# A change to a kernel

A Trainium2 kernel in raw Bass. Each change is traced through the code before it is run; then its result is given, and at the end why.

## The inputs

From the reference program:

~~~python
D_MODEL = 2048
BATCH = 1
SEQ = 256
DEPTH = 2
DEC_BATCH = 1
DEC_SEQ = 32
PAST_LEN = 512
CHUNK = 64
Q_BLOCK = 128
HEAD_DIM = 128
N_HEADS = D_MODEL // HEAD_DIM
H_A = N_HEADS // 2
KV_A = max(H_A // 4, 1)
H_B = N_HEADS - H_A
H_C = N_HEADS // 2
H_D = N_HEADS - H_C
IDX_HEADS = 8
IDX_DIM = 64
TOPK_MAX = 256
T5_BUCKETS = 32
T5_MAX_DIST = 128
D_LEFT_CHUNKS = 8
D_BAND_LEFT = D_LEFT_CHUNKS * CHUNK
D_REL_CLIP = 128
D_FF = 4 * D_MODEL
MIX_WIDTH = N_HEADS * HEAD_DIM
EVEN_SIZES = (H_A * HEAD_DIM, KV_A * HEAD_DIM, KV_A * HEAD_DIM, IDX_HEADS * IDX_DIM, IDX_DIM, IDX_HEADS,
              H_B * HEAD_DIM, H_B * HEAD_DIM, H_B * HEAD_DIM, H_B)
ODD_SIZES = (H_C * HEAD_DIM, H_C * HEAD_DIM, H_C * HEAD_DIM, H_D * HEAD_DIM, H_D * HEAD_DIM, H_D * HEAD_DIM)
EVEN_WIDTH = sum(EVEN_SIZES)
ODD_WIDTH = sum(ODD_SIZES)
N_EVEN = (DEPTH + 1) // 2
N_ODD = DEPTH // 2
EPS = 1e-6
NEG_INF = -1e30
F32 = jnp.float32
kernel_name = "hybrid_streaming_encoder_step"
~~~

The reference program's inputs, by name, type and shape:

~~~text
x_prompt: float32 [1, 256, 2048]
x_sample: float32 [1, 32, 2048]
cache_a_k: float32 [1, 1, 512, 2, 128]
cache_a_v: float32 [1, 1, 512, 2, 128]
cache_a_kidx: float32 [1, 1, 512, 64]
cache_b_k: float32 [1, 1, 512, 8, 128]
cache_b_v: float32 [1, 1, 512, 8, 128]
cache_b_logf: float32 [1, 1, 512, 8]
cache_c_k: float32 [1, 1, 512, 8, 128]
cache_c_v: float32 [1, 1, 512, 8, 128]
cache_d_k: float32 [1, 1, 512, 8, 128]
cache_d_v: float32 [1, 1, 512, 8, 128]
attn_norm: float32 [2, 2048]
mlp_norm: float32 [2, 2048]
w_in_even: float32 [1, 2048, 5200]
w_out_even: float32 [1, 2048, 2048]
w_in_odd: float32 [1, 2048, 6144]
w_out_odd: float32 [1, 2048, 2048]
a_q_norm: float32 [1, 128]
a_k_norm: float32 [1, 128]
b_q_norm: float32 [1, 128]
b_k_norm: float32 [1, 128]
forget_bias: float32 [1, 8]
t5_bias: float32 [32, 8]
d_q_norm: float32 [1, 128]
d_k_norm: float32 [1, 128]
d_rel_bias: float32 [1, 257, 8]
w_up: float32 [2, 2048, 8192]
w_down: float32 [2, 8192, 2048]
~~~

## The kernel

This version passes the check below. Parts that the changes do not touch are left out, as marked.

~~~python
from contextlib import ExitStack
import numpy as np
import concourse.bass as bass
from concourse import mybir
ALU = mybir.AluOpType
ACT = mybir.ActivationFunctionType
AX = mybir.AxisListType
F32 = mybir.dt.float32
F32R = mybir.dt.float32r
P = 128
D = 2048
KT = D // P
TP, TS = 256, 32
T = TP + TS
L = 512 + TS
PAST = 512
H = 8
# ... lines 18 to 24 left out
TOP_P, TOP_S = min(256, TP // 4), min(256, L // 4)
CHUNK = 64
SCALE = HD ** -0.5
REL0 = L - 1
REL = REL0 + TP
GF = 2
CK = 4
CH = KT // CK
CW = CK * GF * P
QUARTERS = 4
IN_A, SMALL_G, IN_B, OUT_G, QG = 8, 1, 12, 8, 16
G_INA = 0
G_SMALL = G_INA + IN_A
G_INB = G_SMALL + SMALL_G
G_OUT0 = G_INB + IN_B
G_MLP0 = G_OUT0 + OUT_G
G_INC = G_MLP0 + QUARTERS * QG
G_IND = G_INC + IN_B
G_OUT1 = G_IND + IN_B
G_MLP1 = G_OUT1 + OUT_G
NG = G_MLP1 + QUARTERS * QG
E_OUT0, E_OUT1 = OUT_G, 2 * OUT_G
HALF_CH = CH // 2
PH = {
    "A": dict(nkv=KV_A, f0=0),
    "B": dict(nkv=H, f0=8),
    "C": dict(nkv=H, f0=0),
    "D": dict(nkv=H, f0=8),
# ... lines 53 to 65 stand in the diff
W_TIES = W_PICK + ROUNDS_P
W_PICK_S = [5, 6, 7, 8, 9, 10, 11, 31, 32, 33, 34, 35, 36, 37, 37, 38, 38]
assert len(W_PICK_S) == ROUNDS_S
W_TIES_S = W_PICK_S[-1] + 1
W_SPREAD = W_TIES_S + 3
HALVES = ((0, TP), (TP, P))
WIDE = TP + P
def jobs_at(ph, w, late_p=0, late_s=None):
    late_s = late_p if late_s is None else late_s
    return [n for n in range(JOBS) if START[ph][n] == w - (late_p if n < H else late_s)]
def norm_pairs_at(ph, w):
    if ph == "C":
        return []
    if ph == "A":
        return [w - W_NORM_A] if W_NORM_A <= w < W_NORM_A + 5 else []
    return [4 + 2 * w, 5 + 2 * w] if w < 2 else []
def early_pair_at(ph, w):
    return [w - W_EARLY[ph]] if W_EARLY[ph] <= w < W_EARLY[ph] + 4 else []
def early_v_at(ph, w):
    i = w - W_EARLY[ph] - 4
    return [2 * i, 2 * i + 1] if 0 <= i < 4 else []
def v_heads_at(ph, w):
    if ph == "A":
        return [w - W_V_A] if W_V_A <= w < W_V_A + KV_A else []
    return list(range(4 * w, 4 * w + 4)) if ph == "C" and w < 2 else []
def build(nc, ins, outs):
    with ExitStack() as ctx:
# ... lines 93 to 95 left out
        def sem(name):
            if name not in sems:
                sems[name] = ctx.enter_context(nc.semaphore(name))
            return sems[name]
# ... lines 100 to 118 left out
        ident = sb("ident", [P, P])
        ones = sb("ones", [P, P])
        upto = sb("upto", [P, P])
        fold = sb("fold", [P, TS])
        rep = sb("rep", [TS, P])
# ... lines 124 to 135 left out
        neg_cum = sb("neg_cum", [H, TP + L])
# ... lines 137 to 141 left out
        ps = ctx.enter_context(nc.psum_tensor("ps", [P, 8, 512], F32))
# ... lines 143 to 148 left out
        def q_tiles(ph, h, n=1):
# ... lines 150 to 153 left out
        def pair_squares(ph, i):
            return sqs_dq[i % 2] if ph == "D" and i >= 4 else sqs[i % 2]
        def v_tile(ph, h):
            return proj[:, 10 + h, :] if ph == "A" else proj[:, 16 + h, :] if ph == "C" else v_bd[:, h, :]
# ... lines 158 to 163 left out
        pt = [scr[:, 640 * i:640 * i + 640] for i in range(2)]
# ... lines 165 to 168 left out
        probs = [tmp[:, 544 * i:544 * i + 544] for i in range(2)]
        addend = [acc[:, 544 * i:544 * i + 544] for i in range(2)]
        v_new, k_past, v_past = {}, {}, {}
        for ph in PH:
            n = PH[ph]["nkv"]
            m = 2 if ph == "A" else 4
            at, k_at, v_at = {"A": (1280, 2048, 3072), "B": (4096, 1280, 7168), "C": (1280, 4352, 6400),
                              "D": (4096, 1280, 7168)}[ph]
            v_new[ph] = scr[:, at:at + 3 * n * HD].rearrange("p (b h d) -> p b h d", b=3, h=n)
            k_past[ph] = s3(k_at, m, PAST)
            v_past[ph] = scr[:, v_at:v_at + m * PAST].rearrange("p (b h d) -> p b h d", b=4, h=m)
        mask_b, mask_bs = scr[:, 9216:9216 + WIDE], scr[:, 9728:9728 + L]
        mask_d = scr[:, 9216:9216 + WIDE]
        ik_p, ik_s = s3(4096, 2, TP), s3(4608, 2, L)
        relu = [scr[:, 5696 + 544 * i:5696 + 544 * i + 544] for i in range(2)]
        score, work = s3(6784, 2, TP), s3(7296, 2, TP)
        score_s, work_s, equal_s = scr[0:TS, 7808:8352], scr[0:TS, 8352:8896], scr[0:TS, 7168:7168 + L]
        sel, sel_s = s3(8896, 2, TP), scr[:, 9408:9408 + L]
# ... lines 187 to 207 left out
        hid_at = {"A": 0, "B": JOBS, "mlp0": 2 * JOBS, "C": 2 * JOBS + 32, "D": 3 * JOBS + 32, "mlp1": 4 * JOBS + 32}
        stored_at = {"A": 3 * 16, "B": 3 * 16, "C": 2 * 16, "D": 2 * 16}
# ... lines 210 to 222 left out
        def _(pe):
# ... lines 224 to 227 left out
            def out_pair(base, lead, half, j, window=None):
                e = base + lead + OUT_G * half + j
                pe.wait_ge(evacuated, e - 1)
                for i in range(HALF_CH):
                    c = base * CH + (OUT_G * half + j) * HALF_CH + i
                    pe.wait_ge(low_ready, c + 1)
                    for k2 in range(CK):
                        k = 8 * half + CK * i + k2
                        high, low = HID(k)
                        for f in range(GF):
# ... lines 238 to 241 left out
                            pe.matmul(out, wh, low, start=False, stop=False)
# ... lines 243 to 252 left out
            def group(n, odd, moving, tiles=GF, rows=P, ready=None, apart=False, lead=0, window=None):
                if not isinstance(n, int) or n >= 2:
                    pe.wait_ge(evacuated, n - 1 + lead)
                for kk in range(CH):
# ... lines 257 to 259 left out
                    for k2 in range(CK):
                        k = kk * CK + k2
                        high, low = moving(k)
                        for f in range(tiles):
# ... lines 264 to 269 left out
                            pe.matmul(out_low, wh, low, start=k == 0 and apart, stop=False)
# ... lines 271 to 317 left out
            def norm_sums(ph, i):
# ... lines 319 to 324 left out
                elif i < 4:
                    b = 4
                    pe.wait_ge(sem("A_s_read" if ph == "B" else "C_s_read"), H if ph == "B" else JOBS)
# ... lines 328 to 336 left out
            def turn_v(ph, h):
# ... lines 338 to 340 left out
                elif ph in "BD":
                    b = 6 + h % 2
                    if h == 0:
                        pe.wait_ge(hid_low_ready, hid_at["A"] + H if ph == "B" else hid_at["C"] + JOBS)
                    if h >= 2:
                        pe.wait_ge(sem(ph + "_v_copied"), h - 1)
                else:
                    b = 4 + h % 4
                    if h >= 4:
                        pe.wait_ge(sem(ph + "_v_copied"), h - 3)
                    if ph == "C" and h == 4:
                        pe.wait_ge(evacuated, G_INC + E_OUT0 + IN_B)
                v = v_tile(ph, h)
                pe.transpose(ps[:, b, 0:128], v[:, 0:128], ident[:, :])
                pe.transpose(ps[:, b, 128:256], v[:, 128:256], ident[:, :])
                pe.transpose(ps[0:TS, b, 256:384], v[:, 256:288], ident[:, :]).then_inc(sem(ph + "_v_turned"), 1)
            def prelude(ph, w):
                for h in v_heads_at(ph, w):
                    turn_v(ph, h)
                for i in norm_pairs_at(ph, w):
                    norm_sums(ph, i)
            def early(ph, w):
                for i in early_pair_at(ph, w):
                    norm_sums(ph, i)
                for h in early_v_at(ph, w):
# ... lines 366 to 375 stand in the diff
                    b = 4 + n % 2
                    q, k = q_tiles(ph, n)[:, 0, :], k_tile(ph, n // REP if ph == "A" else n)
                    for (at, keys), queries in zip(HALVES, (q[:, P:TP], q[:, 0:P])):
                        last = pe.matmul(ps[:, b, at:at + keys], queries, k[:, 0:keys], start=True, stop=ph != "B")
                        if ph == "B":
                            last = pe.matmul(ps[:, b, at:at + keys], ident[0:H, n:n + 1].to_broadcast([H, P]),
                                             neg_cum[:, 0:keys], start=False, stop=True)
                else:
                    u = n - H
                    pe.wait_ge(sem(ph + "_s_read"), n)
                    if ph == "A" and n == H:
                        pe.wait_ge(sem("B_rsqrt"), 4)
                    pe.wait_ge(sem(ph + "_k_past"), 16 * (u + 1) if ph != "A" else 16)
                    for j in range(4):
                        h = 4 * u + j
                        q = q_tiles(ph, h)[:, 0, TP:T]
                        kp, kn = (k_past[ph][:, u, :], u) if ph == "A" else (k_past[ph][:, j, :], h)
                        pairs_ = [(q, kp, k_tile(ph, kn)[:, TP:T])]
                        if ph == "B":
                            pairs_.append((ident[0:H, h:h + 1].to_broadcast([H, TS]), neg_cum[:, TP:TP + PAST],
                                           neg_cum[:, TP + PAST:TP + L]))
                        for m, (lhs, past, new) in enumerate(pairs_):
                            flags = dict(start=m == 0, stop=m == len(pairs_) - 1)
# ... lines 399 to 411 stand in the diff
                    pe.transpose(ps[:, 6, 128:256], p[:, 0:128], ident[:, :])
# ... lines 413 to 427 stand in the diff
                    v = v_new[ph][:, :, n // REP if ph == "A" else n, :]
                    pe.matmul(ps[:, 7, 0:TP], v[:, 0, :], w[:, 0:TP], start=True, stop=False)
                    last = pe.matmul(ps[:, 7, P:TP], v[:, 1, :], w[:, TP:TP + P], start=False, stop=True)
                else:
                    u = n - H
                    pe.wait_ge(sem(ph + "_v_past"), 16 * (u + 1) if ph != "A" else 16)
                    if ph == "A":
                        for b in range(4):
                            pe.matmul(ps[:, 7, 0:P], v_past[ph][:, b, u, :], w[:, b * P:b * P + P],
                                      start=b == 0, stop=False)
                        last = pe.matmul(ps[:, 7, 0:P], v_new[ph][0:TS, 2, u, :], w[0:TS, PAST:PAST + P],
                                         start=False, stop=True)
                    else:
                        for j in range(4):
                            out = ps[:, 7, TS * j:TS * j + TS]
                            for b in range(4):
                                pe.matmul(out, v_past[ph][:, b, j, :], w[:, b * P + TS * j:b * P + TS * j + TS],
                                          start=b == 0, stop=False)
                            last = pe.matmul(out, v_new[ph][0:TS, 2, 4 * u + j, :],
# ... lines 447 to 459 stand in the diff
                pe.wait_ge(evacuated, G_SMALL + 1)
                pe.transpose(ps[:, 6, 0:SMALL], small[:, 0:P], ident[0:SMALL, 0:SMALL])
                pe.transpose(ps[:, 6, SMALL:2 * SMALL], small[:, P:TP], ident[0:SMALL, 0:SMALL])
                pe.transpose(ps[0:TS, 6, 2 * SMALL:3 * SMALL], small[:, TP:T], ident[0:SMALL, 0:SMALL])
                for j in range(4):
                    last = pe.matmul(ps[32 * j:32 * j + 32, 6, 3 * SMALL:3 * SMALL + 2], small[:, TP:T],
                                     ident[0:SMALL, IDX_D + j:IDX_D + j + 5:4], start=True, stop=True)
                last.then_inc(sem("A_iw_turned"), 1)
            def dots(x):
                i, m = x // 4, x % 4
                pe.wait_ge(sem("A_relu"), max(2, x + 1))
                pe.matmul(ps[:, 4 + x % 2, :], proj[:, 12 + m, i * P:i * P + P],
                          ik_p.rearrange("p a b -> p (a b)"), start=True, stop=True).then_inc(sem("A_dots"), 1)
            def sample_dots(u):
                if u == 0:
                    pe.wait_ge(sem("A_ik_set"), 1)
                    pe.wait_ge(sem("A_ik_moved"), 64)
                else:
                    pe.wait_ge(sem("A_relu"), u)
                for j in range(4):
                    h = 4 * u + j
                    q = proj[:, 12 + h // 2, TP:T]
                    pe.matmul(flat[32 * j:32 * j + 32, 2048:2048 + PAST], q, ik_s[:, h % 2, 0:PAST],
                              start=True, stop=True)
                    last = pe.matmul(flat[32 * j:32 * j + 32, 2048 + PAST:2048 + L], q, ik_s[:, h % 2, PAST:L],
                                     start=True, stop=True)
                last.then_inc(sem("A_dots"), 1)
            def fold_quads():
                pe.wait_ge(sem("A_iw_copied"), 1)
                for u in range(2):
                    pe.wait_ge(sem("A_weighted"), u + 1)
                    pe.matmul(flat[0:TS, 3072:3072 + PAST], fold[:, :], relu[u][:, 0:PAST], start=u == 0, stop=u == 1)
                    last = pe.matmul(flat[0:TS, 3072 + PAST:3072 + L], fold[:, :], relu[u][:, PAST:L],
                                     start=u == 0, stop=u == 1)
                last.then_inc(sem("A_scores_s"), 1)
            def spread():
                pe.wait_ge(sem("A_chosen"), 1)
                pe.wait_ge(sem("A_pt_copied"), H)
                pe.wait_ge(hid_low_ready, hid_at["A"] + H)
                pe.wait_ge(sem("B_v_copied"), H)
                pe.matmul(flat[:, 3072:3072 + PAST], rep[:, :], score_s[:, 0:PAST], start=True, stop=True)
                pe.matmul(flat[:, 3072 + PAST:3072 + L], rep[:, :], score_s[:, PAST:L], start=True, stop=True)\
                  .then_inc(sem("A_spread"), 1)
            def window_a(w):
                attend("A", w)
                prelude("A", w)
                early("B", w)
# ... lines 507 to 518 left out
            def window_b(w):
                prelude("B", w)
                attend("B", w)
            def window_c(w):
                prelude("C", w)
                for n in jobs_at("C", w, 3, 4):
                    values("C", n)
                for n in jobs_at("C", w, 3):
                    if n >= H:
                        later_rest(n)
                for n in jobs_at("C", w, 2):
                    later(n)
                for n in jobs_at("C", w):
                    sticks(n)
                early("D", w)
            def window_d(w):
                prelude("D", w)
                attend("D", w)
            def forget():
# ... lines 538 to 546 left out
                for j in range(4):
                    out = ps[32 * j:32 * j + 32, 4, 2 * H:2 * H + 2]
                    for b in range(4):
                        pe.matmul(out, ones[:, 0:TS], lf_past[:, b, j:j + 5:4], start=b == 0, stop=False)
                    pe.matmul(out, upto[0:TS, 0:TS], lf[0:TS, 2, j:j + 5:4], start=False, stop=True)
# ... lines 552 to 560 left out
                out = ps[0:H, 7, 0:TS]
                for a in range(4):
                    pe.matmul(out, lf_past[:, a, :], ones[:, 0:TS], start=a == 0, stop=False)
                pe.matmul(out, lf[0:TS, 2, :], upto[0:TS, 0:TS], start=False, stop=True).then_inc(sem("B_cum"), 1)
            def sticks(n):
# ... lines 566 to 575 left out
                else:
# ... lines 577 to 579 left out
                    for j in range(4):
                        q = proj[:, 4 * u + j, TP:T]
                        for b in range(4):
                            at = 2048 + b * P + TS * j
                            pe.matmul(flat[:, at:at + TS], k_past["C"][:, j, b * P:b * P + P], q, start=True, stop=True)
                    pe.matmul(flat[:, 2560:2560 + P], proj[:, 8, 0:P], proj[:, 4 * u:4 * u + 4, TP:T],
                              start=True, stop=True)
                    for j in range(4):
                        at = 2560 + TS * j
                        last = pe.matmul(flat[0:TS, at:at + TS], proj[:, 8 + 4 * u + j, TP:T],
# ... lines 590 to 617 left out
            phase_beside(G_INB, 0, window_a, WINDOWS["A"])
            out_half(G_OUT0, 0, 0, hid_at["A"] + JOBS, window_b, WINDOWS["B"])
            out_half(G_OUT0, 0, 1, hid_at["B"] + JOBS)
            mlp(G_MLP0, "mlp0", E_OUT0, 1)
            pairs(G_INC, IN_B, X, x_tiles(2), lead=E_OUT0, window=sum_after(2, 1))
            phase_beside(G_IND, E_OUT0, window_c, WINDOWS["C"])
            out_half(G_OUT1, E_OUT0, 0, hid_at["C"] + JOBS, window_d, WINDOWS["D"])
            out_half(G_OUT1, E_OUT0, 1, hid_at["D"] + JOBS)
            mlp(G_MLP1, "mlp1", E_OUT1, 3)
        @block.scalar
        def _(act):
# ... lines 629 to 638 left out
            def gain_high(i, j, n=None):
# ... lines 640 to 642 left out
                for f in (0, 1):
                    last = act.activation(x_high[:, bass.ds(j * 2 + f, 1), :], resid[:, bass.ds(j * 2 + f, 1), :],
                                          ACT.Copy, scale=gains[:, i, bass.ds(j * 2 + f, 1)])
# ... lines 646 to 676 left out
            def rsqrt(ph, i):
                act.wait_ge(sem(ph + "_sums"), i + 1)
                if i >= 2:
                    act.wait_ge(sem(ph + "_normed"), i - 1)
                b = 6 if ph == "A" else 4 if i < 4 else 4 + 2 * (i % 2)
                act.activation(rss[i % 2], ps[:, b:b + 2, 0:T], ACT.Ln, bias=eps[:, :], scale=1.0 / HD)\
                   .then_inc(sem(ph + "_ln"), 1)
                act.wait_ge(sem(ph + "_ln"), i + 1)
                act.activation(rss[i % 2], rss[i % 2], ACT.Exp, scale=-0.5).then_inc(sem(ph + "_rsqrt"), 1)
            def copy_v(ph, h):
                act.wait_ge(sem(ph + "_v_turned"), h + 1)
                b = 4 + h % 4 if ph == "C" else 6 + h % 2
                act.activation(v_new[ph][:, 0:2, h, :], ps[:, b, 0:256].rearrange("p (b d) -> p b d", b=2), ACT.Copy)
                act.activation(v_new[ph][0:TS, 2, h, :], ps[0:TS, b, 256:384], ACT.Copy)\
                   .then_inc(sem(ph + "_v_copied"), 1)
            def prelude(ph, w):
                for h in v_heads_at(ph, w):
                    copy_v(ph, h)
                for i in norm_pairs_at(ph, w):
                    rsqrt(ph, i)
            def early(ph, w):
                for i in early_pair_at(ph, w):
                    rsqrt(ph, i)
                for h in early_v_at(ph, w):
                    copy_v(ph, h)
            def exps(ph, n):
                act.wait_ge(sem(ph + "_logits"), n + 1)
                p, r = probs[n % 2], n % 2
                if n < H:
                    act.activation(p[:, 0:TP], p[:, 0:TP], ACT.Exp, bias=nmax[:, r, 0:1], accum_out=total[:, r, 0:1])
                    act.activation(p[:, TP:WIDE], p[:, TP:WIDE], ACT.Exp, bias=nmax[:, r, 1:2],
                                   accum_out=total[:, r, 1:2]).then_inc(sem(ph + "_exps"), 1)
                else:
                    act.activation(p[:, 0:L], p[:, 0:L], ACT.Exp, bias=nmax[:, r, 0:1], accum_out=total[:, r, 0:1])\
                       .then_inc(sem(ph + "_exps"), 1)
            def pt_copy(ph, n):
# ... lines 713 to 727 stand in the diff
                act.wait_ge(sem(ph + "_mixed"), n + 1)
                f0 = PH[ph]["f0"]
                if n < H:
                    act.activation(hid(True, f0 + n)[:, 0, 0:TP], ps[:, 7, 0:TP], ACT.Copy).then_inc(hid_high_ready, 1)
                else:
                    f = f0 + 4 * (n - H)
                    act.activation(hid(True, f, 4)[:, :, TP:T], ps[:, 7, 0:P].rearrange("p (j t) -> p j t", j=4),
                                   ACT.Copy).then_inc(hid_high_ready, 1)
            def attend(ph, w):
# ... lines 737 to 745 stand in the diff
                if x >= 2:
                    act.wait_ge(sem("A_weighted_p"), x - 1)
                else:
                    act.wait_ge(sem("A_scores_s"), 1)
                act.activation(relu[x % 2][:, 0:512], ps[:, 4 + x % 2, :], ACT.Relu).then_inc(sem("A_relu"), 1)
            def sample_relu(u):
                act.wait_ge(sem("A_dots"), 1 + u)
                act.activation(relu[u][:, 0:L], flat[:, 2048:2048 + L], ACT.Relu).then_inc(sem("A_relu"), 1)
            def forget():
                act.wait_ge(sem("B_bf"), 1)
                act.activation(lf_t[:, :, :], lf[:, :, :], ACT.Abs).then_inc(sem("B_lf_act"), 1)
                act.wait_ge(sem("B_lf_act"), 1)
                act.activation(lf_t[:, :, :], lf_t[:, :, :], ACT.Exp, scale=-1.0).then_inc(sem("B_lf_act"), 1)
                act.wait_ge(sem("B_lf_act"), 2)
                act.activation(lf_t[:, :, :], lf_t[:, :, :], ACT.Ln, bias=one[:, :]).then_inc(sem("B_lf_act"), 1)
            def before(ph):
                def run(w):
                    for n in jobs_at(ph, w, 1):
                        exps(ph, n)
                return run
            def window_a(w):
                prelude("A", w)
                if W_DOTS <= w < W_DOTS + 8:
# ... lines 769 to 774 left out
                early("B", w)
            def window_b(w):
                prelude("B", w)
                attend("B", w)
            def window_d(w):
                prelude("D", w)
                attend("D", w)
# ... lines 782 to 793 left out
            def weights_c(w):
                for n in jobs_at("C", w, 3, 4):
# ... lines 796 to 798 left out
            def window_c(w):
                prelude("C", w)
                for n in jobs_at("C", w, 3, 4):
                    mixed_high("C", n)
                for n in jobs_at("C", w):
                    softplus_part(n)
                early("D", w)
# ... lines 806 to 811 left out
            act.dma_start(ident[:, :], ins["c_ident"]).then_inc(consts, 16)
# ... lines 813 to 835 left out
            chunks_beside(G_INB, IN_WINDOWS, before("A"), window_a, WINDOWS["A"])
            chunks_beside(G_OUT0, OUT_WINDOWS, before("B"), window_b, WINDOWS["B"])
# ... lines 838 to 851 left out
            chunks_beside(G_IND, IN_WINDOWS, weights_c, window_c, WINDOWS["C"])
            chunks_beside(G_OUT1, OUT_WINDOWS, before("D"), window_d, WINDOWS["D"])
# ... lines 854 to 859 left out
        def _(dve):
# ... lines 861 to 865 left out
            def low(n, kk):
                dve.wait_ge(high_ready, n * CH + kk + 1)
                if not isinstance(n, int) or n * CH + kk >= 2:
                    dve.wait_ge(chunk_used, n * CH + (kk - 1))
                dve.tensor_tensor(w_low[:, kk % 2, :], raw[:, kk, :], w_high[:, kk % 2, :].bitcast(F32), ALU.subtract)\
                   .then_inc(low_ready, 1)
            def before(n, last=False, i_norm=None):
                low(n, 2)
                low(n, 3)
                if i_norm is not None:
                    norm(i_norm)
                if not last:
                    low(n + 1, 0)
                dve.wait_ge(chunk_used, (n + 1) * CH)
            rb = rinv[:, :].unsqueeze(1).to_broadcast([P, 2, T])
            def evac_in(n, odd, at, i_norm=None):
                before(n, i_norm=i_norm)
                dve.tensor_tensor(proj[:, bass.ds(at, 2), :], ps[:, 2 * odd:2 * odd + 2, 0:T], rb, ALU.mult)\
                   .then_inc(evacuated, 1)
                low(n + 1, 1)
            def evac_apart(n, odd, out, rows=P, first=False):
                if first:
                    low(1, 0)
                    dve.wait_ge(chunk_used, CH)
                    low(1, 1)
                    norm(0)
                else:
                    before(n)
                    low(n + 1, 1)
                tiles = out.shape[1]
                both = tmp2[0:rows, 0:tiles, :]
                dve.wait_ge(low_sums, n + 1)
                dve.tensor_tensor(both, ps[0:rows, 2 * odd:2 * odd + tiles, 0:T], both, ALU.add).then_inc(summed, 1)
                dve.wait_ge(summed, n + 1)
                dve.tensor_tensor(out, both, rinv[0:rows, :].unsqueeze(1).to_broadcast([rows, tiles, T]), ALU.mult)\
                   .then_inc(evacuated, 1)
            def evac_up(n, lead, odd, j, t, i_norm=None):
# ... lines 903 to 911 stand in the diff
                                  ALU.subtract).then_inc(hid_low_ready, 1)
            def HH(t):
                return t + HH_BASE[0]
            HH_BASE = [0]
            def evac_add(n, odd, j, last=False):
                before(n, last)
                r = resid[:, bass.ds(j * 2, 2), :]
                dve.tensor_tensor(r, r, ps[:, 2 * odd:2 * odd + 2, 0:T], ALU.add).then_inc(evacuated, 1)
                if not last:
                    low(n + 1, 1)
            def gain_low(i, j, x_at):
                dve.wait_ge(x_high_ready, x_at)
                for f in (0, 1):
                    last = dve.scalar_tensor_tensor(
                        x_low[:, bass.ds(j * 2 + f, 1), :], resid[:, bass.ds(j * 2 + f, 1), :],
                        gains[:, i, bass.ds(j * 2 + f, 1)], x_high[:, bass.ds(j * 2 + f, 1), :].bitcast(F32),
                        ALU.mult, ALU.subtract)
                last.then_inc(x_low_ready, 1)
            def norm(i):
                dve.wait_ge(ss_ready, i + 1)
                dve.tensor_scalar(mean_sq, ps[:, 6 if i == 0 else 4, 0:T], 1.0 / D, EPS, ALU.mult, ALU.add).then_inc(mean_ready, 1)
                dve.wait_ge(mean_ready, i + 1)
                dve.wait_ge(rinv_ready, i + 1)
# ... lines 935 to 943 left out
            def phase_beside(base, prev, window, windows):
                first, second = window
                for w in range(max(IN_WINDOWS, windows)):
                    first(w)
                    if w < IN_WINDOWS:
# ... lines 949 to 959 left out
                        low(c // CH, c % CH)
                    second(w)
            def out_chunk(base, lead, half, w):
# ... lines 963 to 969 left out
                low((c + 2) // CH, (c + 2) % CH)
            def out_beside(base, lead, window, windows):
                first, second = window
                for w in range(max(OUT_WINDOWS, windows)):
                    first(w)
                    if w < OUT_WINDOWS:
                        out_chunk(base, lead, 0, w)
                    second(w)
            def last_half(base, lead, i_norm):
                for j in range(OUT_G):
                    for i in range(HALF_CH):
                        out_chunk(base, lead, 1, HALF_CH * j + i)
                    dve.wait_ge(evacuated, base + lead + OUT_G + j + 1)
                    gain_low(i_norm, j, 8 * i_norm + j + 1)
            def prelude(ph, w, early=False):
                for i in (early_pair_at if early else norm_pairs_at)(ph, w):
                    if early and i == 0:
                        dve.wait_ge(evacuated, G_INB + 8 if ph == "B" else G_IND + E_OUT0 + 8)
                    dve.wait_ge(sem(ph + "_rsqrt"), i + 1)
                    g = {"A": 0, "B": 2, "D": 4}[ph] + (i >= 4 if ph == "A" else i < 4)
                    pair = norm_pair(ph, i)
                    dve.scalar_tensor_tensor(pair, pair, qk_gain[:, g:g + 1], rss[i % 2], ALU.mult, ALU.mult)\
                       .then_inc(sem(ph + "_normed"), 1)
            def logits(ph, n):
                dve.wait_ge(sem(ph + "_scored"), n + 1)
                if n >= 2:
                    dve.wait_ge(sem(ph + "_turned"), n - 1)
                p, r = probs[n % 2], n % 2
                if ph == "B":
                    if n == 0:
                        dve.wait_ge(sem("B_masks"), 32)
                    if n < H:
                        for i, (at, keys) in enumerate(HALVES):
                            last = dve.scalar_tensor_tensor(
                                p[:, at:at + keys], ps[:, 4 + n % 2, at:at + keys], cum_q[:, 1 - i, n:n + 1],
                                mask_b[:, at:at + keys], ALU.add, ALU.add)
                    else:
                        last = dve.scalar_tensor_tensor(p[:, 0:L], flat[:, 2048:2048 + L],
                                                        cum_qs[:, n - H:n - H + 1], mask_bs, ALU.add, ALU.add)
                else:
                    if ph == "A" or n < H:
                        dve.wait_ge(sem(ph + "_addend"), n + 1)
                    else:
                        dve.wait_ge(sem(f"{ph}_bias{n % 2}"), 16 * (n // 2 + 1))
                    if n < H:
                        last = dve.tensor_tensor(p[:, 0:WIDE], ps[:, 4 + n % 2, 0:WIDE], addend[n % 2][:, 0:WIDE], ALU.add)
                    else:
                        last = dve.tensor_tensor(p[:, 0:L], flat[:, 2048:2048 + L], addend[n % 2][:, 0:L], ALU.add)
                last.then_inc(sem(ph + "_s_read"), 1)
                dve.wait_ge(sem(ph + "_s_read"), n + 1)
                if n < H:
                    for i, (at, keys) in enumerate(HALVES):
                        last = dve.tensor_reduce(nmax[:, r, i:i + 1], p[:, at:at + keys], AX.X, ALU.max, negate=True)
                    last.then_inc(sem(ph + "_logits"), 1)
                else:
                    dve.tensor_reduce(nmax[:, r, 0:1], p[:, 0:L], AX.X, ALU.max, negate=True)\
                       .then_inc(sem(ph + "_logits"), 1)
            def normalize(ph, n):
                dve.wait_ge(sem(ph + "_exps"), n + 1)
                p, r = probs[n % 2], n % 2
                m = 2 if n < H else 1
                link(dve.reciprocal(inv[:, r, 0:m], total[:, r, 0:m]))
                if n < H:
                    dve.tensor_scalar(p[:, 0:TP], p[:, 0:TP], inv[:, r, 0:1], None, ALU.mult)
                    dve.tensor_scalar(p[:, TP:WIDE], p[:, TP:WIDE], inv[:, r, 1:2], None, ALU.mult)\
                       .then_inc(sem(ph + "_probs"), 1)
                else:
                    dve.tensor_scalar(p[:, 0:L], p[:, 0:L], inv[:, r, 0:1], None, ALU.mult)\
                       .then_inc(sem(ph + "_probs"), 1)
            def mixed_low(ph, n):
                dve.wait_ge(hid_high_ready, hid_at[ph] + n + 1)
                f0 = PH[ph]["f0"]
                if n < H:
                    dve.tensor_tensor(hid(False, f0 + n)[:, 0, 0:TP], ps[:, 7, 0:TP],
                                      hid(True, f0 + n)[:, 0, 0:TP].bitcast(F32),
                                      ALU.subtract).then_inc(hid_low_ready, 1)
                else:
                    f = f0 + 4 * (n - H)
                    dve.tensor_tensor(hid(False, f, 4)[:, :, TP:T], ps[:, 7, 0:P].rearrange("p (j t) -> p j t", j=4),
                                      hid(True, f, 4)[:, :, TP:T].bitcast(F32), ALU.subtract).then_inc(hid_low_ready, 1)
# ... lines 1050 to 1056 stand in the diff
                    for n in jobs_at(ph, w, 1):
                        normalize(ph, n)
                return run
            def pick_round(c, score_ap, work_ap, rows, r, rounds):
                t8 = top8[0:rows, c, :]
                link(dve.max(t8, score_ap if r == 0 else work_ap))
                if r < rounds - 1:
                    link(dve.match_replace(work_ap, t8, score_ap if r == 0 else work_ap, -3e38))
            def pick_ties(c, score_ap, work_ap, sel_ap, eq_ap, rows, keep, out01, step):
                last, missing = top8[0:rows, c, 7:8], need[0:rows, c:c + 1]
                if step == 0:
                    link(dve.tensor_scalar(sel_ap, score_ap, last, None, ALU.is_gt, ALU.add, accum_out=missing))
                    link(dve.tensor_scalar(missing, missing, -1.0, float(keep), ALU.mult, ALU.add))
                    link(dve.tensor_scalar(eq_ap, score_ap, last, None, ALU.is_equal))
                if step == 1:
                    link(dve.tensor_tensor_scan(work_ap, eq_ap, eq_ap, 0.0, ALU.add, ALU.max))
                if step == 2:
                    link(dve.scalar_tensor_tensor(eq_ap, work_ap, missing, eq_ap, ALU.is_le, ALU.mult))
                    return dve.tensor_tensor(out01, sel_ap, eq_ap, ALU.add)
            def weigh_dots(x):
                i, m = x // 4, x % 4
                if x == 0:
                    dve.wait_ge(sem("A_chunk_mask"), 16)
                dve.wait_ge(sem("A_relu"), 3 + x)
# ... lines 1081 to 1090 left out
            def weigh_sample(u):
                dve.wait_ge(sem("A_relu"), 1 + u)
                dve.tensor_scalar(relu[u][:, 0:L], relu[u][:, 0:L], iw_s[:, u:u + 1], None, ALU.mult)\
                   .then_inc(sem("A_weighted"), 1)
            def copy_iw():
                dve.wait_ge(sem("A_iw_turned"), 1)
                dve.tensor_copy(iwbf[:, 0:2, :], ps[:, 6, 0:2 * SMALL].rearrange("p (i c) -> p i c", i=2)[:, :, IDX_D:SMALL])
                dve.tensor_copy(iwbf[0:TS, 2, :], ps[0:TS, 6, 2 * SMALL + IDX_D:3 * SMALL])
# ... lines 1099 to 1109 left out
            def copy_cum():
# ... lines 1111 to 1114 left out
                dve.tensor_scalar(neg_cum[:, TP:TP + L], flat[0:H, 3072:3072 + L], -1.0, None, ALU.mult)\
                   .then_inc(sem("B_cum_copied"), 1)
                dve.wait_ge(sem("B_cum_copied"), 1)
            def window_a(w):
# ... lines 1119 to 1123 left out
                if w == W_FOLD:
                    dve.wait_ge(sem("A_scores_s"), 1)
                    dve.tensor_copy(score_s, flat[0:TS, 3072:3072 + L]).then_inc(sem("A_score_copied"), 1)
# ... lines 1127 to 1136 left out
                prelude("B", w, early=True)
# ... lines 1138 to 1149 left out
                for r in range(ROUNDS_S):
                    if W_PICK_S[r] == w:
                        pick_round(2, score_s, work_s, TS, r, ROUNDS_S)
                if W_TIES_S <= w < W_TIES_S + 3:
                    ins_ = pick_ties(2, score_s, work_s, sel_s[0:TS, :], equal_s, TS, TOP_S, score_s,
# ... lines 1155 to 1157 left out
                if w == W_SPREAD:
                    dve.wait_ge(sem("A_spread"), 1)
                    dve.tensor_scalar(sel_s, flat[:, 3072:3072 + L], -1.0, -NEG, ALU.add, ALU.mult)\
                       .then_inc(sem("A_sel_s"), 1)
            def window_b(w):
                prelude("B", w)
                attend("B", w)
            def window_d(w):
                prelude("D", w)
                attend("D", w)
            def keeps(n):
# ... lines 1169 to 1178 left out
                else:
                    dve.tensor_scalar(k[:, 0:PAST], y[:, 0:PAST], -1.0, None, ALU.mult)
                    dve.tensor_tensor(k[:, PAST:640].rearrange("p (j t) -> p j t", j=4),
                                      y[:, PAST:640].rearrange("p (j t) -> p j t", j=4),
                                      mask_cn.unsqueeze(1).to_broadcast([P, 4, TS]), ALU.mult)\
# ... lines 1184 to 1186 left out
            def log_weights(n):
# ... lines 1188 to 1193 left out
                else:
                    dve.wait_ge(sem("C_later"), H + 2 * (n - H) + 1)
                    dve.tensor_tensor(x[:, PAST:640], y[:, PAST:640], ps[:, 6, 0:P], ALU.add)\
                       .then_inc(sem("C_later_read"), 1)
            def log_weights_rest(n):
                x, y = xs[n % 2], ys[n % 2]
                dve.wait_ge(sem("C_later"), H + 2 * (n - H) + 2)
                dve.tensor_tensor(x[:, 0:PAST], y[:, 0:PAST], ps[:, 6, :], ALU.add).then_inc(sem("C_later_read"), 1)
            def clear_weights(w):
                for n in jobs_at("C", w, 3, 4):
# ... lines 1204 to 1208 left out
                    else:
                        xn = x[:, PAST:640].rearrange("p (j t) -> p j t", j=4)
                        dve.scalar_tensor_tensor(xn, xn, -1.0, mask_cn.unsqueeze(1).to_broadcast([P, 4, TS]),
                                                 ALU.mult, ALU.mult).then_inc(sem("C_weighted"), 1)
            def window_c(w):
                if w == 0:
                    scale_q()
                for n in jobs_at("C", w, 3, 4):
                    mixed_low("C", n)
                for n in jobs_at("C", w, 3):
                    if n >= H:
                        log_weights_rest(n)
                for n in jobs_at("C", w, 2):
                    log_weights(n)
                for n in jobs_at("C", w):
# ... lines 1224 to 1226 left out
                prelude("D", w, early=True)
# ... lines 1228 to 1235 left out
            for kk, j0, j1 in START_ORDER:
                low(0, kk)
# ... lines 1238 to 1258 left out
            dve.tensor_copy(ik_s[0:IDX_D, 0, PAST:L], small[0:IDX_D, TP:T]).then_inc(sem("A_ik_set"), 1)
# ... lines 1260 to 1262 left out
            phase_beside(G_INB, "A", (before_chunk("A"), window_a), WINDOWS["A"])
            dve.wait_ge(evacuated, G_INB + IN_B)
            out_beside(G_OUT0, 0, (before_chunk("B"), window_b), WINDOWS["B"])
# ... lines 1266 to 1282 left out
            phase_beside(G_IND, "C", (clear_weights, window_c), WINDOWS["C"])
            dve.wait_ge(evacuated, G_IND + E_OUT0 + IN_B)
            out_beside(G_OUT1, E_OUT0, (before_chunk("D"), window_d), WINDOWS["D"])
# ... lines 1286 to 1292 left out
        def _(pool):
# ... lines 1294 to 1315 left out
            def squares(ph, first, end):
                for i in range(first, end):
                    if ph in "BD" and i % 2 == 0:
                        lead = 0 if ph == "B" else E_OUT0
                        pool.wait_ge(evacuated, (G_INB if ph == "B" else G_IND) + lead + 4 + i + 2)
# ... lines 1321 to 1328 left out
            def bias(ph, n):
                if n >= 2:
                    pool.wait_ge(sem(ph + "_s_read"), n - 1)
                a, rows = (addend[n % 2][:, 0:WIDE], ins["bias_" + ph][n]) if n < H else \
                    (addend[n % 2][:, 0:L], ins[f"bias_{ph}_s"][n - H])
                pool.dma_start(a, rows).then_inc(sem(f"{ph}_bias{n % 2}"), 16)
            def masked(ph, n):
                pool.wait_ge(sem(f"{ph}_bias{n % 2}"), 16 * (n // 2 + 1))
                a = addend[n % 2][:, 0:WIDE] if n < H else addend[n % 2][:, 0:L]
# ... lines 1338 to 1365 left out
            pool.dma_start(ik_s[0:IDX_D, 0, 0:PAST], ins["ik_past"]).then_inc(sem("A_ik_moved"), 16)
            pool.dma_start(ik_s[IDX_D:P, 1, 0:PAST], ins["ik_past"]).then_inc(sem("A_ik_moved"), 16)
            pool.dma_start(sel, ins["mask_d"].rearrange("p (i s) -> p i s", i=2)).then_inc(sem("A_chunk_mask"), 16)
            pool.dma_start(k_past["A"], ins["k_past_A"]).then_inc(sem("A_k_past"), 16)
            pool.dma_start(v_past["A"], ins["v_past_A"]).then_inc(sem("A_v_past"), 16)
            pool.wait_ge(sem("A_ik_set"), 1)
            pool.dma_start(ik_p[IDX_D:P, 1, :], small[0:IDX_D, 0:TP]).then_inc(sem("A_ik_moved"), 16)
            pool.dma_start(ik_s[IDX_D:P, 1, PAST:L], small[0:IDX_D, TP:T]).then_inc(sem("A_ik_moved"), 16)
            squares("A", 0, 5)
            pool.wait_ge(sem("A_normed"), 5)
# ... lines 1376 to 1384 left out
            squares("B", 0, 4)
# ... lines 1386 to 1392 left out
            squares("B", 4, 6)
            pool.wait_ge(hid_low_ready, hid_at["B"])
            load_quad("B", 0)
            load_quad_v("B", 0)
            squares("B", 6, 8)
            second_quad("B")
# ... lines 1399 to 1403 left out
            load_quad("C", 0)
            load_quad_v("C", 0)
# ... lines 1406 to 1410 left out
            second_quad("C")
            pool.wait_ge(hid_low_ready, hid_at["D"])
            pool.dma_start(mask_d, ins["mask_d"][:, 0:WIDE]).then_inc(sem("D_mask"), 16)
            load_quad("D", 0)
            load_quad_v("D", 0)
            squares("D", 0, 4)
            pool.wait_ge(sem("D_normed"), 4)
            store("d_k", k_bd[:, :, :], "D_stored")
            squares("D", 4, 8)
            pool.wait_ge(sem("D_mask"), 16)
            addends("D", 0, JOBS)
            second_quad("D")
# ... lines 1423 to 1429 left out
def kernel(**inputs):
# ... lines 1431 to 1434 left out
    a = {k: _np.asarray(v) for k, v in inputs.items()}
# ... lines 1436 to 1446 left out
    narrow = _np.zeros((D, GF * P), f32)
    narrow[:, 0:SMALL] = _np.concatenate([ik, iw, bf], 1)
    def mlp(i):
        up, down = a["w_up"][i], a["w_down"][i]
        parts = []
        for q in range(QUARTERS):
            parts += [groups(up[:, q * D:(q + 1) * D]), groups(down[q * D:(q + 1) * D])]
# ... lines 1454 to 1460 left out
    s, t = _np.arange(L)[:, None], _np.arange(L)[None, :]
# ... lines 1462 to 1467 left out
    mask_cn = _np.zeros((P, TS), f32)
    mask_cn[0:TS] = strict[0:TS, 0:TS]
# ... lines 1470 to 1474 left out
    j_t = _np.arange(P) % TS
    fold = (j_t[:, None] == _np.arange(TS)[None, :]).astype(f32)
    def quads_k(c):
        return c.transpose(1, 2, 0).reshape(2, -1, HD, PAST).transpose(0, 2, 1, 3)
# ... lines 1479 to 1481 left out
    arrays = {
# ... lines 1483 to 1490 left out
        "k_past_A": ka.transpose(1, 0, 2, 3).reshape(HD, 2, PAST),
# ... lines 1492 to 1498 left out
        "mask_bs": causal[PAST + j_t],
# ... lines 1500 to 1503 left out
    for ph, rows in (("A", a["t5_bias"][bucket].T), ("D", a["d_rel_bias"][0][clip].T)):
        arrays["bias_" + ph] = rows[:, REL0 + s.T[:, 0:TP] - t.T[0:TP]].reshape(H, 2, P, TP)[:, ::-1]\
            .transpose(0, 2, 1, 3).reshape(H, P, 2 * TP)[:, :, 0:WIDE]
        arrays[f"bias_{ph}_s"] = rows[:, REL0 + s.T - t.T[PAST:L]].reshape(2, P, L)
    for ph in "BCD":
        arrays["k_past_" + ph] = quads_k(a[f"cache_{ph.lower()}_k"][0, 0])
        arrays["v_past_" + ph] = quads_v(a[f"cache_{ph.lower()}_v"][0, 0])
    arrays = {k: _np.ascontiguousarray(v) for k, v in arrays.items()}
# ... lines 1512 to 1514 left out
    ins = {k: nc.dram_tensor("in_" + k, v.shape, _mybir.dt.from_np(v.dtype), kind="ExternalInput").ap() for k, v in arrays.items()}
    outs = {k: nc.dram_tensor("out_" + k, v, _mybir.dt.float32, kind="ExternalOutput").ap() for k, v in shapes.items()}
    build(nc, ins, outs)
    res = _run(nc, [{"in_" + k: v for k, v in arrays.items()}], core_ids=[0]).results[0]
    y = res["out_y"].transpose(2, 1, 0).reshape(T, D)
# ... lines 1520 to 1528 left out
~~~

## The check

Each version is built for the chip and then run in the instruction-level simulator with its race detector on. The run must end, and the outputs must be finite and agree with the reference within bounds. A version can fail by a data race, a semaphore race, a deadlock, NaN or inf, wrong values, a read of memory that it has not written, or a refusal by the build. The simulator fills memory that was never written with NaN and refuses most reads of bytes that still belong to an earlier tile. The race detector takes semaphore waits and drains, with what follows from them, as order. Queue order serves between TensorE's matmuls and transposes, except in the row-tile case below; on another engine it does not order a compute instruction's write after an earlier compute instruction's read, whatever the distance. It also counts as data races, when nothing orders them, two engines on one PSUM bank and 32-partition quadrant, reads included; two matmuls from different row tiles of one tiling mode into one bank and quadrant; and two Pool instructions in which different Q7 cores both read or both write the same 16 partitions, the cores being counted from each operand's start partition. A wait on an engine's compute instruction covers its earlier compute instructions. Most reads of SBUF or PSUM bytes last written under another tensor's name are refused, padding included.

## Change 1, to the kernel above

~~~diff
--- before.py
+++ after.py
@@ -53,13 +53,13 @@
 }
 JOBS = H + 2
 START = {
-    "A": [23 + n for n in range(H)] + [43, 46],
-    "B": [2 + n for n in range(H)] + [10, 12],
+    "A": [23 + n for n in range(H)] + [43, 44],
+    "B": [1 + n for n in range(H)] + [9, 11],
     "C": [1 + 3 * n for n in range(H)] + [25, 29],
-    "D": [2 + n for n in range(H)] + [10, 12],
+    "D": [1 + n for n in range(H)] + [9, 11],
 }
 W_EARLY = {"B": 33, "D": 34}
-WINDOWS = {ph: s[-1] + (5 if ph == "C" else 4) for ph, s in START.items()}
+WINDOWS = {ph: s[-1] + (5 if ph == "C" else 3) for ph, s in START.items()}
 IN_WINDOWS, OUT_WINDOWS = IN_B * CH, OUT_G * HALF_CH
 W_DOTS_S, W_FOLD, W_DOTS, W_NORM_A, W_V_A, W_PICK, W_LF = 2, 4, 4, 5, 10, 12, 13
 ROUNDS_P, ROUNDS_S = TOP_P // 8, TOP_S // 8
@@ -366,10 +366,15 @@
                     turn_v(ph, h)
             def scores(ph, n):
                 c = PH[ph]
-                if n == 0:
-                    pe.wait_ge(sem(ph + "_normed"), (8 + c["nkv"]) // 2)
-                    if ph == "A":
-                        pe.wait_ge(sem("B_cum_copied"), 1)
+                if n == 0 and ph == "A":
+                    pe.wait_ge(sem("A_normed"), (8 + c["nkv"]) // 2)
+                    pe.wait_ge(sem("B_cum_copied"), 1)
+                if ph in "BD" and n < H:
+                    pe.wait_ge(sem(ph + "_normed"), 4 + n // 2 + 1)
+                    if n == 0:
+                        pe.wait_ge(sem(ph + "_ln"), 7)
+                    if n == 1:
+                        pe.wait_ge(sem(ph + "_ln"), 8)
                 if n < H:
                     if n >= 2:
                         pe.wait_ge(sem(ph + "_s_read"), n - 1)
@@ -399,13 +404,10 @@
                             pe.matmul(flat[32 * j:32 * j + 32, 2048:2048 + PAST], lhs, past, **flags)
                             last = pe.matmul(flat[32 * j:32 * j + 32, 2048 + PAST:2048 + L], lhs, new, **flags)
                 last.then_inc(sem(ph + "_scored"), 1)
-            def turn_rest(ph, n):
-                pe.wait_ge(sem(ph + "_pt_copied"), H + 2 * (n - H) + 1)
-                pe.transpose(ps[0:TS, 6, 0:P], probs[n % 2][:, PAST:L], ident[:, :]).then_inc(sem(ph + "_turned"), 1)
             def turn(ph, n):
                 pe.wait_ge(sem(ph + "_probs"), n + 1)
                 if n >= 1:
-                    pe.wait_ge(sem(ph + "_pt_copied"), n if n <= H else n + (n - H))
+                    pe.wait_ge(sem(ph + "_pt_copied"), n)
                 p = probs[n % 2]
                 if n < H:
                     pe.transpose(ps[:, 6, 0:128], p[:, 256:384], ident[:, :])
@@ -413,15 +415,15 @@
                     pe.transpose(ps[:, 6, 256:384], p[:, 128:256], ident[:, :]).then_inc(sem(ph + "_turned"), 1)
                 else:
                     for b in range(4):
-                        last = pe.transpose(ps[:, 6, b * P:b * P + P], p[:, b * P:b * P + P], ident[:, :])
-                    last.then_inc(sem(ph + "_turned"), 1)
+                        pe.transpose(ps[:, 6, b * P:b * P + P], p[:, b * P:b * P + P], ident[:, :])
+                    pe.transpose(ps[0:TS, 5, 384:512], p[:, PAST:L], ident[:, :]).then_inc(sem(ph + "_turned"), 1)
             def values(ph, n):
                 c = PH[ph]
                 w = xs[n % 2] if ph == "C" else pt[n % 2]
                 if ph == "C":
                     pe.wait_ge(sem("C_weighted"), n + 1)
                 else:
-                    pe.wait_ge(sem(ph + "_pt_copied"), n + 1 if n < H else H + 2 * (n - H + 1))
+                    pe.wait_ge(sem(ph + "_pt_copied"), n + 1)
                 if n >= 1:
                     pe.wait_ge(hid_low_ready, hid_at[ph] + n)
                 if n < H:
@@ -447,13 +449,10 @@
                                              w[0:TS, PAST + TS * j:PAST + TS * j + TS], start=False, stop=True)
                 last.then_inc(sem(ph + "_mixed"), 1)
             def attend(ph, w):
-                for n in jobs_at(ph, w, 2, 3):
+                for n in jobs_at(ph, w, 2):
                     values(ph, n)
                 for n in jobs_at(ph, w, 1):
                     turn(ph, n)
-                for n in jobs_at(ph, w, 2):
-                    if n >= H:
-                        turn_rest(ph, n)
                 for n in jobs_at(ph, w):
                     scores(ph, n)
             def turn_iw():
@@ -713,15 +712,12 @@
                 w = pt[n % 2]
                 if n >= 2:
                     act.wait_ge(sem(ph + "_mixed"), n - 1)
+                act.wait_ge(sem(ph + "_turned"), n + 1)
                 if n < H:
-                    act.wait_ge(sem(ph + "_turned"), n + 1)
                     act.activation(w[:, 0:384], ps[:, 6, 0:384], ACT.Copy).then_inc(sem(ph + "_pt_copied"), 1)
                 else:
-                    act.wait_ge(sem(ph + "_turned"), H + 2 * (n - H) + 1)
-                    act.activation(w[:, 0:512], ps[:, 6, 0:512], ACT.Copy).then_inc(sem(ph + "_pt_copied"), 1)
-            def pt_copy_rest(ph, n):
-                act.wait_ge(sem(ph + "_turned"), H + 2 * (n - H) + 2)
-                act.activation(pt[n % 2][0:TS, 512:640], ps[0:TS, 6, 0:P], ACT.Copy).then_inc(sem(ph + "_pt_copied"), 1)
+                    act.activation(w[:, 0:512], ps[:, 6, 0:512], ACT.Copy)
+                    act.activation(w[0:TS, 512:640], ps[0:TS, 5, 384:512], ACT.Copy).then_inc(sem(ph + "_pt_copied"), 1)
             def mixed_high(ph, n):
                 if n == 0 and ph in "BD":
                     act.wait_ge(sem(ph + "_stored"), stored_at[ph])
@@ -737,9 +733,6 @@
                 for n in jobs_at(ph, w, 1):
                     pt_copy(ph, n)
                 for n in jobs_at(ph, w, 2):
-                    if n >= H:
-                        pt_copy_rest(ph, n)
-                for n in jobs_at(ph, w, 2, 3):
                     mixed_high(ph, n)
             def dots_relu(x):
                 act.wait_ge(sem("A_dots"), 3 + x)
@@ -903,9 +896,9 @@
                 before(n, i_norm=i_norm)
                 dve.scalar_tensor_tensor(tmp2, ps[:, 2 * odd:2 * odd + 2, 0:T], 0.0, rb, ALU.max, ALU.mult)\
                    .then_inc(evacuated, 1)
-                low(n + 1, 1)
                 dve.wait_ge(evacuated, n + lead + 1)
                 dve.tensor_tensor(tmp2, tmp2, tmp2, ALU.mult).then_inc(squared, 1)
+                low(n + 1, 1)
                 dve.wait_ge(squared, t + 1)
                 dve.wait_ge(hid_high_ready, HH(t) + 1)
                 dve.tensor_tensor(hid(False, 2 * j, 2), tmp2, hid(True, 2 * j, 2).bitcast(F32),
@@ -1050,7 +1043,7 @@
             def attend(ph, w):
                 for n in jobs_at(ph, w):
                     logits(ph, n)
-                for n in jobs_at(ph, w, 2, 3):
+                for n in jobs_at(ph, w, 2):
                     mixed_low(ph, n)
             def before_chunk(ph):
                 def run(w):
~~~

### Trace

1. Hunks in order.
- START: A's last job 46→44; B and D one window earlier, samples at 9, 11; WINDOWS is last+3 outside C.
- PE `scores`: B/D wait `_normed` per job, plus `_ln` 7 (n=0) and 8 (n=1).
- PE `turn_rest` removed; `turn` waits `_pt_copied` n.
- PE `turn`, sample jobs: a fifth transpose into `ps[0:TS, 5, 384:512]`; one `_turned` per job. `values` waits `_pt_copied` n+1.
- PE `attend`: `values` two windows late for all jobs.
- ACT `pt_copy`: waits `_turned` n+1, reads bank 6 and then `ps[0:TS, 5, 384:512]`; `pt_copy_rest` removed.
- ACT `attend`: `mixed_high` at lag 2.
- DVE `evac_up`: `low(n + 1, 1)` moves after the squaring.
- DVE `attend`: `mixed_low` at lag 2.

2. Window counts. A: WINDOWS=47; job 9 starts at 44, turns at 45, values at 46, inside. W_SPREAD = 39+3 = 42, inside. B/D: WINDOWS=14; job 9 values at 13, inside. `_turned` and `_pt_copied` now reach 10 per phase; the largest printed waits are n+1 = 10. DVE `logits` waits `_turned` n−1: job 8 needs 7, job 9 needs 8, which means turn(7) done, the last reader of `probs[1]`. Counts agree.

3. The banks. The passing code reads `flat[:, 3072:3072+L]` as banks 6–7, so `flat` column 2048 is bank 4, column 0. Sample scores write `flat[32j:32j+32, 2048:2560]` (bank 4) and `2560:2592` (bank 5, columns 0–31) for j=0..3, all four quadrants. DVE `logits` reads `flat[:, 2048:2048 + L]`, so bank 5 quadrant 0 included. The new transpose writes bank 5, partitions 0–31, columns 384–511. The columns are disjoint, but the Trainium skill, "PSUM — Partial Sum Buffer", states that two engines on one bank × quadrant collide even at different addresses, reads included.

4. Phase A by hand, jobs 8 (start 43) and 9 (start 44). PE `attend` order is values, turn, scores.
- w=43: PE scores(8); DVE logits(8) raises `A_s_read` to 9.
- w=44: PE turn(8) waits `A_probs`≥9 and `A_pt_copied`≥8, writes bank 6 and bank 5 quadrant 0, raises `A_turned` to 9. Then scores(9).
- w=44: ACT pt_copy(8) waits `A_turned`≥9, then reads `ps[0:TS, 5, 384:512]` and raises `A_pt_copied` to 9.
- w=45: PE turn(9) waits `A_pt_copied`≥9; values(8) at w=45 waits the same.

5. Is scores(9) ordered against ACT's bank-5 read in pt_copy(8)? Its waits are `A_s_read`≥9 and `A_k_past`≥16; `B_rsqrt` applies to n==H only. `A_s_read` 9 comes from logits(8), which precedes turn(8) through `_logits`, `_exps`, `_probs`. No wait on `A_pt_copied`≥9 stands before it; PE's first such wait comes in window 45. Could the chunk handshake close it? PE issues turn(8) and scores(9) inside one call of `attend("A", w)`, with no wait between them except those two. In the other direction ACT's pt_copy(8) waits `A_mixed`≥7 and `A_turned`≥9, both raised before scores(9). ACT's `window_a(44)` begins with `prelude("A", 44)`, empty, and the dots branch covers w 4–11 only. Lines 769–774 are left out. For ACT to follow scores(9) it needs something derived from `A_scored`≥10 or from a later PE instruction's increment; exps(9) has the first, and it belongs to window 45. The placement of `before` against chunk waits in `chunks_beside` is left out. So the PE write of bank 5, partitions 0–31, columns 0–31 (j=0) and the ACT read of bank 5, partitions 0–31 are unordered. This is a PSUM bank conflict.

6. A second pair in the same window. DVE logits(9) waits `A_scored`≥10, `A_turned`≥8 and `A_addend`≥10, then reads bank 5 quadrant 0. None of these follows `A_pt_copied` 9. ACT's read and DVE's read of that bank and quadrant are also unordered by the printed lines.

7. Phases B and D, jobs at 9 and 11.
- turn(8) at w=10 follows `_probs`≥9, hence logits(8)'s read of bank 5. Closed.
- values(8) at w=11 waits `_pt_copied`≥9 ahead of scores(9) on PE's queue, so scores(9) and logits(9) follow ACT's read. The two-window gap closes what phase A leaves open.
- turn(9) at w=12 waits `_probs`≥10 and `_pt_copied`≥9. Closed.
- Job 7 used bank 5; scores(8) waits `_s_read`≥8.

8. B/D start at window 1. Norm pairs 4, 5 run at w=0 and 6, 7 at w=1; `rsqrt` reads banks b:b+2 with b=4 for i=4, 6 and b=6 for i=5, 7. scores(0) writes bank 4 after `_ln`≥7, the Ln of pair 6, last reader of banks 4–5. scores(0) needs pair 4, `_normed`≥5; job 7 needs 4+3+1 = 8. At w=2 turn(0) writes bank 6, which pair 7's Ln reads. PE order is turn(0), then scores(1), so the `_ln`≥8 wait comes after it. What orders them? turn(0) waits `_probs`≥1, after `_exps`≥1; ACT runs exps(0) in `before(2)`, after rsqrt(7) in window 1, and a wait on a compute instruction covers that engine's earlier compute instructions. Closed by `pe.wait_ge(sem(ph + "_probs"), n + 1)`.

9. Deadlock at w=1? `window_b` runs `prelude` before `attend` on every engine, so norm_sums(6), (7) are issued before scores(0) waits `_ln`≥7. rsqrt(6) needs `_normed`≥5, raised in DVE's w=0. DVE's prelude(1) needs `_rsqrt` 7 and 8 before logits(0); rsqrt(7) needs `_normed`≥6, also from w=0. No cycle among these. Part of `norm_sums` and of the Pool order is left out.

10. Lag 2 for `values`. values(9) waits `hid_low_ready`≥hid_at+9, raised by mixed_low(8) one or two windows earlier; bank 7 stays ordered. In A, `spread` writes banks 6–7 at about window 42, and turn(8) now as before comes at 44; logits(8) needs its addend, whose waits are left out. pt_copy(9) writes `pt[1]` after `_mixed`≥8, values(7) being its last reader.

11. Operands of the new transpose: input `p[:, 512:544]`, 128×32 fp32; output 32 partitions × 128 columns within one bank, written before ACT reads it under the name `ps`. Legal, and the bytes land in `pt[..][0:TS, 512:640]` as before. Its clearing of bank 5's written-bits harms nothing, since the next scores start with `start=True`.

12. `evac_up`: `low(n + 1, 1)` keeps its own waits (`high_ready`, `chunk_used`). The squaring waits only on `evacuated`, raised by the line just above on DVE. `low` still precedes the `hid_high_ready` wait. The `evacuated` wait no longer precedes nothing new of concern: `low` touches `w_low` only. No cycle.

13. Weighing. Steps 5 and 6 give an unordered PE write and ACT read, and an ACT/DVE read pair, on bank 5 quadrant 0 in phase A window 44. The missing order holds on every schedule, and phase A comes before B and D, whose new accesses close. The forecast is a data race by PSUM bank conflict between scores("A", 9) and pt_copy("A", 8).

Verdict before the run: it fails with a data race (chance of passing: 7 in 100).

### Result

The version failed with a data race.

~~~text
PsumBankConflict: PSUM bank conflict (core 0): Activation READ(ps) and the earlier PE WRITE(ps) both use PSUM bank 5, partitions 0-31, and nothing orders them: the earlier instruction is PE instruction #2097 and engine Activation is only synchronized with PE instructions through #2095.
Prior Instruction I-2414 :  PE Matmult out=[dt.float32@ps_set+2560:[[4096, 32], [1, 32]]] in=[dt.float32@proj_set+2848:[[6912, 128], [1, 32]], dt.float32@proj_set+1408:[[6912, 128], [1, 32]]] start_tensor_calc=True stop_tensor_calc=True tile_size=(128, 32) tile_position=(0, 0) 
Current Instruction I-20761 : ACT Activation out=[dt.float32@scr_set+512:[[10320, 32], [1, 128]]] in=[dt.float32@ps_set+2944:[[4096, 32], [1, 128]], 0, 1, 0] func=ActivationFunctionType.Copy  update:S[A_pt_copied]++1
~~~

## Trying a fix

Step 5 found it: `ps_set+2560` is `scores("A", 9)`, j = 0, and Activation's `ps_set+2944` into `scr_set+512` is `pt_copy("A", 8)`. The change set it off by starting job 9 at 44. Starting at 45 puts `values(8)` and its `_pt_copied` wait first, as step 7 shows for B and D.

~~~diff
--- before.py
+++ after.py
@@ -54,5 +54,5 @@
 JOBS = H + 2
 START = {
-    "A": [23 + n for n in range(H)] + [43, 44],
+    "A": [23 + n for n in range(H)] + [43, 45],
     "B": [1 + n for n in range(H)] + [9, 11],
     "C": [1 + 3 * n for n in range(H)] + [25, 29],
~~~

In window 45 PE runs `values(8)`, which waits for `A_pt_copied` 9, before `scores(9)`. The bank 5 write and DVE's later read in `logits(9)` therefore both follow ACT's read. WINDOWS["A"] becomes 48, equal to IN_WINDOWS, and job 9 turns at 46 and multiplies values at 47. No new wait is added. The remaining risk is a second fault in B or D, whose earlier start may touch buffers placed in left-out lines. Chance of passing: 77 in 100.

The patched version failed with a data race.

~~~text
RaceCondition: Single-core race (core 0)
WRITE(tmp) without proper synchronization with prior op READ(tmp) which is DVE instruction #344, but this WRITE is only synchronized with DVE instructions through #341.
Prior Instruction I-24190 : DVE TensorScalarPtr wait:S[B_rsqrt]>=7 out=[dt.float32@proj_set+5760:[[6912, 128], [1, 576]]] in=[dt.float32@proj_set+5760:[[6912, 128], [1, 576]], dt.float32@qk_gain_set+2:[[6, 128], [1, 1]], dt.float32@tmp_set:[[1152, 128], [1, 576]]] op0=AluOpType.mult reverse0=False op1=AluOpType.mult reverse1=False apply_transpose=False is_tensor_scalar_addr=False is_scalar_tensor_tensor=True is_tensor_tensor_scan=False negate_second_output=False  update:S[B_normed]++1
[cut]
~~~

### A second try, on top of the first

The bank conflict is gone and the fault it hid shows. The prior op is `prelude("B", 1)` on pair 6: it waits for `B_rsqrt` 7 and reads `rss[0]`, `tmp_set` columns 0 to 575. The writer is cut; it is likely `logits("B", 0)` into `probs[0]`, tmp columns 0 to 543. The change cut the wait of `scores(0)` from `_normed` 8 to 5. DVE's wait for `_rsqrt` 8 covers only `_normed` 6, which `rsqrt(7)` awaited, so nothing covers pair 6's read, and queue order does not serve on DVE. `probs[1]`, columns 544 to 1087, meets `rss[0]` as well and likely `rss[1]`, which pair 7 reads. D runs the same code. A wait in `logits` for `_normed` 8 at job 0 covers every pair in both phases and keeps PE's per-job waits.

~~~diff
--- before.py
+++ after.py
@@ -985,4 +985,6 @@
                        .then_inc(sem(ph + "_normed"), 1)
             def logits(ph, n):
+                if n == 0 and ph in "BD":
+                    dve.wait_ge(sem(ph + "_normed"), 8)
                 dve.wait_ge(sem(ph + "_scored"), n + 1)
                 if n >= 2:
~~~

DVE issues all eight normalizations before `logits(0)` in window 1, so `_normed` reaches exactly 8 without any step of `logits`; the wait cannot deadlock. All later writes of `probs` on DVE follow it, and ACT and PE inherit it through `_logits` and `_probs`. What remains is a buffer in left-out lines, such as the squares, that the old wait for 8 in `scores` also protected. PE issues its norm sums earlier, which makes that less likely. Chance of passing: 80 in 100.

The patched version passed the check.

The run confirms that nothing else in the check fails once both patches stand; the patched version was not run on a chip. Both patches remove the reported faults. The writer in the second message was cut, so `logits("B", 0)` was inferred; the pass with only a wait added in `logits` bears it out. The first gives up A's start at 44. For job 0 a wait for `_normed` 7 covers the reported read; 8 also awaits pair 7, whose place in `rss[1]` was guessed from left-out lines. Another place for the first: a wait for `A_pt_copied` 9 in `scores` at job 9.

## Why change 1 failed

By the Trainium skill, "PSUM — Partial Sum Buffer", two engines on one bank and quadrant need order, even at disjoint columns. In the original kernel `pt_copy_rest` read bank 6, so the sample score writes met no ACT copy from bank 5.

The second fault falls under the check's rule that outside TensorE queue order does not order a write after an earlier read on the same engine. In the original kernel `scores(0)` waited for `_normed` 8, and `logits(0)` waited for `_scored`, so DVE wrote `probs` only after every normalization had finished.

A chip can be harmed by the first: by that page an overlap raises `PSUM_COLLISION` and can return wrong reads. The second is a breach of the check's rule for one engine's queue; the runs do not show that a chip is harmed by it.

The trace in hindsight. The forecast was right, and step 5 decided it. The message settles step 5's doubt about left-out lines: no chunk handshake orders the pair. Step 6's second pair, logits(9) against pt_copy(8), is not reported; in the patched version `A_scored` 10 follows `A_pt_copied` 9. Step 3's bank mapping was inferred, and offset 2560 confirms it.

Step 12 is wrong in one detail: `low` writes `w_low`, but it also reads `raw` and `w_high`.

Steps 8 and 9 followed the banks and the semaphore counts of the earlier start in B and D, but not the reuse of `tmp` by `rss` and `probs`. The first try's run failed there, in phase B. Step 13 calls the new accesses of B and D closed. With the wait in `logits` added, the patched version passed with those accesses to bank 5 unchanged. What step 8 (order of `before(2)`), step 9 (`norm_sums`, Pool order) and step 10 (`spread` window, addend waits) took from left-out lines led to no reported fault.

To carry over. When a PSUM result moves into spare columns of a bank in use, list every engine's access to that bank and quadrant per window and find the waits that order each pair of accesses by different engines, reads included. Redo this where the same change shortens the gap between jobs, since the gap may have supplied the order. When a change lowers a wait count, list every buffer that the old count protected, those on the waiting engine's successors included.
